# A change to a kernel

A Trainium2 kernel in Tile. Each change is traced through the code before it is run; then its result is given, and at the end why.

## The inputs

From the reference program:

~~~python
D_MODEL = 1024
BATCH = 1
SEQ = 1024
DEPTH = 2
GRID_W = 64
CTX_LEN = 256
HEAD_DIM = 64
ATTN_HEADS = (D_MODEL // 2) // HEAD_DIM
ATTN_KV_HEADS = 2
ATTN_WIDTH = ATTN_HEADS * HEAD_DIM
KV_WIDTH = ATTN_KV_HEADS * HEAD_DIM
Q_BLOCK = 128
ROPE_THETA = 10000.0
HG_DIM = 64
HG_HEADS = (D_MODEL // 4) // HG_DIM
HG_WIDTH = HG_HEADS * HG_DIM
HG_CHUNK = 64
F_MIN = 1e-30
FT_DIM = 64
FT_GROUPS = (D_MODEL // 4) // FT_DIM
FT_WIDTH = FT_GROUPS * FT_DIM
MIX_WIDTH = ATTN_WIDTH + HG_WIDTH + FT_WIDTH
PROJ_WIDTH = ATTN_WIDTH + 2 * KV_WIDTH + 5 * HG_WIDTH + FT_WIDTH
D_FF = 2816
CONV_W = 3
ALPHA = (2 * DEPTH) ** 0.25
BETA = (8 * DEPTH) ** -0.25
EPS = 1e-6
kernel_name = 'hymba_style_hgrn2_fnet_gqa_prefix_dit'
_drawn_inputs = setup_inputs
def setup_inputs(seed: int = 0) -> dict:
    key = jax.random.key(seed)
    ks = jax.random.split(key, 21)
    f32 = jnp.float32
    def nrm(k, shape, s):
        return jax.random.normal(k, shape, f32) * s
    return {
        'x': nrm(ks[0], (BATCH, SEQ, D_MODEL), 1.0),
        'c': nrm(ks[1], (BATCH, D_MODEL), 1.0),
        'ctx': nrm(ks[2], (BATCH, CTX_LEN, D_MODEL), 1.0),
        'c_ctx': nrm(ks[3], (D_MODEL,), 1.0),
        'w_ada': nrm(ks[4], (DEPTH, D_MODEL, 6 * D_MODEL), 0.5 * D_MODEL ** -0.5),
        'b_ada': nrm(ks[5], (DEPTH, 6 * D_MODEL), 0.02),
        'w_in': nrm(ks[6], (DEPTH, D_MODEL, PROJ_WIDTH), D_MODEL ** -0.5),
        'q_norm': 1.0 + nrm(ks[7], (DEPTH, HEAD_DIM), 0.02),
        'k_norm': 1.0 + nrm(ks[8], (DEPTH, HEAD_DIM), 0.02),
        'hg_lb': nrm(ks[9], (DEPTH, 2, HG_WIDTH), 0.5),
        'hg_norm': 1.0 + nrm(ks[10], (DEPTH, HG_DIM), 0.02),
        'ft_w': nrm(ks[11], (DEPTH, FT_GROUPS, FT_DIM, FT_DIM), FT_DIM ** -0.5),
        'w_out': nrm(ks[12], (DEPTH, MIX_WIDTH, D_MODEL), BETA * MIX_WIDTH ** -0.5),
        'ln1_g': 1.0 + nrm(ks[13], (DEPTH, D_MODEL), 0.02),
        'ln1_b': nrm(ks[14], (DEPTH, D_MODEL), 0.02),
        'w_up': nrm(ks[15], (DEPTH, D_MODEL, 2 * D_FF), D_MODEL ** -0.5),
        'conv_w': nrm(ks[16], (DEPTH, CONV_W, 2 * D_FF), CONV_W ** -0.5),
        'conv_b': nrm(ks[17], (DEPTH, 2 * D_FF), 0.02),
        'w_down': nrm(ks[18], (DEPTH, D_FF, D_MODEL), BETA * D_FF ** -0.5),
        'ln2_g': 1.0 + nrm(ks[19], (DEPTH, D_MODEL), 0.02),
        'ln2_b': nrm(ks[20], (DEPTH, D_MODEL), 0.02),
    }
def setup_inputs(seed=0):
    import zlib
    import numpy as np
    out = dict(_drawn_inputs(seed))
    spreads = {}
    factors = {'ctx': 8.0,
     'c_ctx': 8.0,
     'b_ada': 5.413,
     'q_norm': 8.0,
     'k_norm': 8.0,
     'hg_lb': 8.0,
     'hg_norm': 30.217,
     'conv_b': 8.0}
    for name, (base, spread) in spreads.items():
        noise = np.random.default_rng([zlib.crc32(name.encode()), seed]).standard_normal(out[name].shape)
        drawn = base * np.exp(spread * noise) if base else spread * noise
        out[name] = __import__('jax').numpy.asarray(drawn.astype(out[name].dtype))
    for name, factor in factors.items():
        out[name] = (out[name] * factor).astype(out[name].dtype)
    return out
~~~

## The kernel

This version passes the check below. Parts that the changes do not touch are left out, as marked.

~~~python
from contextlib import ExitStack, nullcontext
from itertools import chain, product
import numpy as np
import concourse.bass as bass
import concourse.tile as tile
from concourse import mybir
from concourse.masks import make_identity
from concourse._compat import with_exitstack
F32 = mybir.dt.float32
F32R = mybir.dt.float32r
I32 = mybir.dt.int32
AF = mybir.ActivationFunctionType
ALU = mybir.AluOpType
AX = mybir.AxisListType
PSUM = bass.MemoryType.PSUM
P = 128
D = 1024
KD = D // P
SEQ = 1024
CTX = 256
T = CTX + SEQ
NT = T // P
NCT = CTX // P
DEPTH = 2
HD = 64
NH = 8
HG = 4
DFF = 2816
NJ = DFF // P
ALPHA = (2 * DEPTH) ** 0.25
EPS = 1e-6
F_MIN = 1e-30
GRID_W = 64
ROPE_THETA = 10000.0
# ... lines 35 to 41 stand in the diff
P_BUFS = {512: 10, 256: 5}
AHEAD = {"qk": 50, "max": 50, "exp": 0, "pt": 0, "split": 0, "pv": 0}
SIDE = {"p1": (0, 0), "ft": (0, 0), "hg": (0, 0)}
C_Q, C_KV, C_HQ, C_HI, C_FF, C_FB, C_HG, C_FT = 0, 512, 768, 1024, 1280, 1536, 1792, 2048
def shape_constants():
    f32 = np.float32
    nf = HD // 4
    inv = np.power(f32(ROPE_THETA), -np.arange(nf, dtype=f32) / f32(nf)).astype(f32)
    tok = np.arange(SEQ)
    cos, sin = [], []
    for pos in (tok // GRID_W, tok % GRID_W):
        ang = (pos.astype(f32)[:, None] * inv).astype(f32)
        co, si = np.cos(ang).astype(f32), np.sin(ang).astype(f32)
        cos += [co, co]
        sin += [-si, si]
    out = {"k_cos": np.concatenate(cos, 1), "k_sin": np.concatenate(sin, 1)}
    for nm, n in (("x", SEQ), ("c", CTX)):
        h = n // 2
        nrm = 1.0 / np.sqrt(n * HD)
        a = 2 * np.pi * ((np.arange(h)[:, None] * np.arange(h)[None, :]) % n) / n
        out[f"k_ct_{nm}"] = (np.cos(a) * nrm).astype(f32)
        out[f"k_st_{nm}"] = (np.sin(a) * nrm).astype(f32)
        out[f"k_alt_{nm}"] = (np.where(np.arange(h) % 2 == 0, nrm, -nrm)).astype(f32)[None, :]
    a = 2 * np.pi * ((np.arange(HD)[:, None] * np.arange(HD)[None, :]) % HD) / HD
    z = np.zeros((HD, HD))
    out["k_cd"] = np.block([[np.cos(a), z], [z, np.cos(a)]]).astype(f32)
    out["k_sd"] = np.block([[np.sin(a), z], [z, np.sin(a)]]).astype(f32)
    s, t = np.arange(P)[:, None], np.arange(32)[None, :]
    out["k_mask"] = np.stack([(((s % 32) >> v) == ((t >> v) ^ 1)) for v in range(5)], 1).astype(np.int32)
    return out
@with_exitstack
def hybrid_backbone_kernel(ctx: ExitStack, tc: tile.TileContext, A: dict, out: bass.AP):
    nc = tc.nc
    def pool(name, bufs=1, **kw):
        return tc.tile_pool(name=name, bufs=bufs, reuse_waits="tile", **kw)
    const = ctx.enter_context(pool("const"))
    wp = ctx.enter_context(pool("wp"))
    sm = ctx.enter_context(pool("sm", 2))
    def ahead(what):
        return tc.high_priority(offset=AHEAD[what]) if AHEAD[what] else nullcontext()
    def f32(ap):
        return ap.bitcast(F32)
    def scratch(name, shape, dt=F32):
        return tc.dram_tile(shape, dt, name=name)
    ident = const.tile([P, P], F32, name="ident")
    make_identity(nc, ident)
    identr = const.tile([P, P], F32R, name="identr")
    nc.scalar.copy(identr, ident)
    zcol = const.tile([P, KD], F32, name="zcol")
    nc.vector.memset(zcol, 0.0)
    mhalf = const.tile([P, KD], F32, name="mhalf")
    nc.vector.memset(mhalf, -0.5)
    def rsqrt(o, x, eps):
        nc.gpsimd.tensor_scalar(out=o, in0=x, scalar1=eps, scalar2=None, op0=ALU.add)
        nc.gpsimd.tensor_tensor(out=o, in0=o, in1=mhalf[:, 0:o.shape[-1]], op=ALU.pow)
    def w_raw(src, shape, rp=None, nraw=2, tag="raw"):
        raw = (rp or wp).tile([P, 1024], F32, tag=tag, bufs=nraw, name="raw")
        v = raw.rearrange("p (a b) -> p a b", a=shape[0])
        nc.sync.dma_start(out=v, in_=src)
        return raw, v
    def w_split(src, shape, hp=None, tag="", bufs=3, eng=None, rp=None, nraw=2):
        raw, _ = w_raw(src, shape, rp, nraw)
        hp = hp or wp
        hi = hp.tile([P, 1024], F32R, tag="whi" + tag, bufs=bufs, name="whi")
        lo = hp.tile([P, 1024], F32R, tag="wlo" + tag, bufs=bufs, name="wlo")
        nc.scalar.copy(hi, raw)
        (eng or nc.gpsimd).tensor_tensor(out=lo, in0=raw, in1=f32(hi), op=ALU.subtract)
        return tuple(t.rearrange("p (a b) -> p a b", a=shape[0]) for t in (hi, lo))
    def w_stream(units):
        ahead = [w_split(*units[0])]
        for n in range(len(units)):
            if n + 1 < len(units):
                ahead.append(w_split(*units[n + 1]))
            yield ahead.pop(0)
    def mm3(o, a, b, start, stop):
# ... lines 117 to 153 left out
    def condition_columns(pp):
# ... lines 155 to 157 left out
        nc.scalar.activation(out=scol[:, :, 0], in_=cols["ccol"], func=AF.Silu)
        nc.scalar.activation(out=scol[:, :, 1], in_=cols["cccol"], func=AF.Silu)
    def parameter_columns(pp):
# ... lines 161 to 179 left out
        nc.scalar.activation(out=lbt, in_=lbt, func=AF.Exp)
        nc.vector.tensor_tensor(out=lb, in0=lbt[:, 0:4], in1=lbt[:, 4:8], op=ALU.add)
        nc.vector.reciprocal(out=lb, in_=lb)
        nc.vector.tensor_tensor(out=lb, in0=lb, in1=lbt[:, 4:8], op=ALU.mult)
        nc.vector.tensor_scalar(out=omlb, in0=lb, scalar1=-1.0, scalar2=1.0, op0=ALU.mult, op1=ALU.add)
# ... lines 185 to 187 left out
    def ada(l, i, u, rp, nraw, tag, bank):
        acc = psu([P, 256], "pada", bank)
        wsrc = A["w_ada"][l].rearrange("k (i g u n) -> i u k g n", i=3, g=4, u=2)
        for k in range(KD):
            _, raw = w_raw(wsrc[i, u, k * P:(k + 1) * P], (4, 256), rp, nraw, tag)
            for g in range(4):
                nc.tensor.matmul(acc[32 * g:32 * g + 32, :], lhsT=scol[:, k, :], rhs=raw[:, g, :],
# ... lines 195 to 203 left out
        nc.vector.tensor_tensor(out=row, in0=acc, in1=bias, op=ALU.add)
        dst = ada_d[l].rearrange("s (i g u n) -> i u s g n", i=3, g=4, u=2)
        for g in range(4):
            nc.sync.dma_start(out=dst[i, u, :, g, :], in_=row[32 * g:32 * g + 2, :])
# ... lines 208 to 219 left out
    def mod_cols(l, which, ln, s):
# ... lines 221 to 229 left out
        nc.vector.tensor_tensor(out=b, in0=bb, in1=a, op=ALU.mult)
        nc.vector.tensor_tensor(out=b, in0=b, in1=sh, op=ALU.add)
        nc.vector.tensor_tensor(out=a, in0=a, in1=g, op=ALU.mult)
# ... lines 233 to 239 left out
    def put_T(yt, dst, c0, pp, bufs=2, tag="u"):
        for half in range(2):
            t = transposed(yt, half, tag)
            st = pp.tile([P, 4, P], F32, tag="stT", bufs=bufs, name="stT")
            if half:
                nc.vector.tensor_copy(st, t.rearrange("p (q n) -> p q n", q=4))
            else:
                nc.scalar.copy(st, t.rearrange("p (q n) -> p q n", q=4))
            nc.sync.dma_start(
                out=dst[half * 512:(half + 1) * 512, c0:c0 + P].rearrange("(q p) n -> p q n", p=P), in_=st
            )
    def modulate(hi, lo, raw, src, cols, eng):
        a, b = cols
        nc.vector.tensor_scalar(out=raw, in0=src, scalar1=a, scalar2=b, op0=ALU.mult, op1=ALU.add)
        nc.scalar.copy(hi, raw)
# ... lines 255 to 264 left out
    BLK = [(0, CTX), (CTX, 512), (CTX + 512, 512)]
# ... lines 266 to 290 left out
    def project_xs(ww, hT, use, tiles, acc_tile, stages):
        wv = [next(ww), next(ww)]
        for i in tiles:
            b, o = blk_of(i)
            acc = acc_tile([P, 256], "pxs")
            for k in range(KD):
                w = wv[k // 4]
                mm3(acc, (hT[b][0][:, k, o:o + P], hT[b][1][:, k, o:o + P]),
                    (w[0][:, k % 4, :], w[1][:, k % 4, :]), k == 0, k == KD - 1)
            stages.push(use(i, acc))
            yield 2.7
    def project_ws(ww, hT, dst, blks, acc_tile, st, stages, block_first=False, keep=None):
        wv = {}
        for x, y in product(blks, range(2)) if block_first else product(range(2), blks):
            b, cc = (x, y) if block_first else (y, x)
            if cc not in wv:
                wv[cc] = next(ww)
            wh, wl = wv[cc]
            o, n = BLK[b]
            acc = acc_tile([P, 512], "pws")
            for k in range(KD):
                mm3(acc[:, 0:n], (wh[:, k, :], wl[:, k, :]), (hT[b][0][:, k, :], hT[b][1][:, k, :]),
# ... lines 313 to 315 left out
            t = st.tile([P, 512], F32, tag="ev", bufs=2, name="ev")
            if keep:
                keep(t[:, 0:n], acc[:, 0:n], cc)
            elif cc % 2:
                nc.vector.tensor_copy(t[:, 0:n], acc[:, 0:n])
            else:
                nc.scalar.copy(t[:, 0:n], acc[:, 0:n])
            nc.sync.dma_start(out=dst[cc, :, o:o + n], in_=t[:, 0:n])
            stages.push(None)
            yield 2.5e-3 * n
    def project_qkv(l, ww, hT, st, S, bg, tiles):
        xs_tiles = [i for i in tiles if l == 0 or i >= NCT]
        gq = st.tile([P, 2, HD], F32, name="gq")
        nc.sync.dma_start(out=gq[:, 0, :], in_=A["q_norm"][l, :].partition_broadcast(P))
        nc.sync.dma_start(out=gq[:, 1, :], in_=A["k_norm"][l, :].partition_broadcast(P))
        nc.vector.tensor_scalar(out=gq[:, 1, :], in0=gq[:, 1, :], scalar1=8.0, scalar2=None, op0=ALU.mult)
        def norm_rope(i, acc, nh, gi, tab):
            w = nh * HD
            av = acc.rearrange("p (h c) -> p h c", h=nh)
            sq = st.tile([P, 256], F32, tag="sq", bufs=1, name="sq")
            sv = sq[:, 0:w].rearrange("p (h c) -> p h c", h=nh)
            nc.scalar.activation(out=sv, in_=av, func=AF.Square)
            ss = st.tile([P, 4], F32, tag="ss", bufs=4, name="ss")
            nc.vector.tensor_reduce(out=ss[:, 0:nh], in_=sv, axis=AX.X, op=ALU.add)
            rsqrt(ss[:, 0:nh], ss[:, 0:nh], 64 * EPS)
            qa = st.tile([P, 256], F32, tag="qa", bufs=3, name="qa")
            qav = qa[:, 0:w].rearrange("p (h c) -> p h c", h=nh)
            if i < NCT:
                nc.vector.tensor_tensor(out=qav, in0=av, in1=gq[:, gi, None, :].to_broadcast([P, nh, HD]), op=ALU.mult)
            else:
                x = i - NCT
                qb = st.tile([P, 256], F32, tag="qb", bufs=2, name="qb")
                nc.vector.tensor_tensor(out=qav, in0=av, in1=tab[:, x, 0, None, :].to_broadcast([P, nh, HD]), op=ALU.mult)
                q5 = acc.rearrange("p (h a r f) -> p h a r f", h=nh, a=2, r=2)
                b5 = qb[:, 0:w].rearrange("p (h a r f) -> p h a r f", h=nh, a=2, r=2)
                s5 = tab[:, x, 1, :].rearrange("p (a r f) -> p a r f", a=2, r=2)
                for r in range(2):
                    nc.vector.tensor_tensor(
                        out=b5[:, :, :, r, :], in0=q5[:, :, :, 1 - r, :],
                        in1=s5[:, None, :, r, :].to_broadcast([P, nh, 2, 16]), op=ALU.mult)
                nc.vector.tensor_tensor(out=qa[:, 0:w], in0=qa[:, 0:w], in1=qb[:, 0:w], op=ALU.add)
            yield
            nc.vector.tensor_tensor(out=qav, in0=qav, in1=ss[:, 0:nh, None].to_broadcast([P, nh, HD]), op=ALU.mult)
            return qav
        def rope_table(gi, nm):
            tab = st.tile([P, SEQ // P, 2, HD], F32, tag="ropeg", bufs=2, name=nm)
            nc.sync.dma_start(out=tab[:, :, 0, :], in_=A["k_cos"].rearrange("(i p) c -> p i c", p=P))
            nc.sync.dma_start(out=tab[:, :, 1, :], in_=A["k_sin"].rearrange("(i p) c -> p i c", p=P))
            nc.gpsimd.tensor_tensor(
                out=tab[:, :, 0, :], in0=tab[:, :, 0, :],
                in1=gq[:, gi, None, :].to_broadcast([P, SEQ // P, HD]), op=ALU.mult)
            gv = gq[:, gi, :].rearrange("p (a r f) -> p a r f", a=2, r=2)
            tv = tab.rearrange("p i w (a r f) -> p i w a r f", a=2, r=2)
            for r in range(2):
                nc.gpsimd.tensor_tensor(
                    out=tv[:, :, 1, :, r, :], in0=tv[:, :, 1, :, r, :],
                    in1=gv[:, None, :, 1 - r, :].to_broadcast([P, SEQ // P, 2, 16]), op=ALU.mult)
            return tab
        KT, V = S["KT"], S["V"]
        ktab, qtab = rope_table(1, "ktab"), rope_table(0, "qtab")
        def started(g):
            next(g)
            return g
        def use_kv(i, acc):
            vv = acc[:, 128:256].rearrange("p (h c) -> p h c", h=2)
            nc.scalar.copy(V[:, i, :, 0, :], vv)
            nc.scalar.copy(V[:, i, :, 2, :], vv)
            nc.vector.tensor_tensor(out=V[:, i, :, 1, :], in0=vv, in1=f32(V[:, i, :, 0, :]), op=ALU.subtract)
            kr = yield from norm_rope(i, acc[:, 0:128], 2, 1, ktab)
            k3 = st.tile([P, 2, 3, HD], F32R, tag="k3", bufs=4, name="k3")
            nc.scalar.copy(k3[:, :, 0, :], kr)
            nc.vector.tensor_tensor(out=k3[:, :, 1, :], in0=kr, in1=f32(k3[:, :, 0, :]), op=ALU.subtract)
            nc.scalar.copy(k3[:, :, 2, :], kr)
            yield
            t = psu([P, 4, P], "pkt", "d")
            for h in range(2):
                for w in range(2):
                    nc.tensor.transpose(t[:, 2 * h + w, :].bitcast(F32R),
                                        in_=k3[:, h, w:w + 2, :].rearrange("p a c -> p (a c)"), identity=identr)
            nc.vector.tensor_copy(KT[:, :, i * P:(i + 1) * P], t)
        def use_q(half, i, acc):
            qr = yield from norm_rope(i, acc, 4, 0, qtab)
            s2 = st.tile([P, 4, 2, HD], F32R, tag="s2", bufs=4, name="s2")
            nc.scalar.copy(s2[:, :, 0, :], qr)
            nc.gpsimd.tensor_tensor(out=s2[:, :, 1, :], in0=qr, in1=f32(s2[:, :, 0, :]), op=ALU.subtract)
            yield
            t = psu([P, 4, P], "pqt", "d")
            for h in range(4):
                nc.tensor.transpose(t[:, h, :].bitcast(F32R), in_=s2[:, h, :, :].rearrange("p a c -> p (a c)"),
                                    identity=identr)
            qt = st.tile([P, 4, P], F32R, tag="qt", bufs=2, name="qt")
            nc.scalar.copy(qt, t)
            nc.sync.dma_start(out=S["QT"][i][:, 4 * half:4 * half + 4, :], in_=f32(qt))
        def forget(d):
            def keep(t, acc, cc):
                nc.scalar.activation(out=t, in_=acc, func=AF.Sigmoid)
                if l > 0:
                    lb, omlb = lbs
                    x = 2 * d + cc
                    nc.vector.tensor_scalar(out=t, in0=t, scalar1=omlb[:, x:x + 1], scalar2=lb[:, x:x + 1],
                                            op0=ALU.mult, op1=ALU.add)
                nc.vector.tensor_scalar(out=t, in0=t, scalar1=F_MIN, scalar2=None, op0=ALU.max)
            return keep
        def silu(t, acc, cc):
            nc.scalar.activation(out=t, in_=acc, func=AF.Sigmoid)
            nc.vector.tensor_tensor(out=t, in0=t, in1=acc, op=ALU.mult)
        stages = Stages()
        ws = lambda name, blks, keep: project_ws(ww, hT, S[name], blks, psu, st, stages, False, keep)
        xs = lambda use, tl: project_xs(ww, hT, lambda i, acc: started(use(i, acc)), tl, psu, stages)
        if l > 0:
            for _ in project_ws(ww, hT, S["hq"], (2, 1), psu, st, stages, True, silu):
                next(bg, None)
        for part in (xs(use_kv, tiles), xs(lambda i, acc: use_q(0, i, acc), xs_tiles),
                     xs(lambda i, acc: use_q(1, i, acc), xs_tiles), ws("sf", (0, 1, 2), forget(0)),
                     ws("sb", (0, 1, 2), forget(1))) + (() if l else (ws("hq", (0, 1, 2), silu),)):
            for _ in part:
                next(bg, None)
        stages.flush()
    def project_rest(l, ww, hT, st, S, psn):
        xs_tiles = range(NT) if l == 0 else range(NCT, NT)
# ... lines 436 to 449 stand in the diff
    def attention(l, S, ap, psn, finished):
        KT, V = S["KT"], S["V"]
        units = [(i, pr) for i in TILES if l == 0 or i >= NCT for pr in range(NH // 2)]
        state = {}
        def keys(i):
            return NCT if i < NCT else NT
        def score(i, pr):
            nk = keys(i)
            segs = [(s, min(512, nk * P - s)) for s in range(0, nk * P, 512)]
            ns = len(segs)
            if pr == 0:
                qt = ap.tile([P, NH, P], F32R, tag="qt", bufs=1, name="qt")
                nc.gpsimd.dma_start(out=qt, in_=S["QT"][i])
                su = ap.tile([P, NH, 3], F32, tag="su", bufs=2, name="su")
                state["q", i] = qt, su
            qt, su = state["q", i]
            kv = pr // 2
            ps2 = []
            for h in (2 * pr, 2 * pr + 1):
                mx = ap.tile([P, 4], F32, tag="mx", bufs=4, name="mx")
                sc, p = [], []
                for j, (s0, n) in enumerate(segs):
                    t = psn.tile([P, 512], F32, tag="s", bufs=3, name="ps_s")
                    with ahead("qk"):
                        nc.tensor.matmul(t[:, 0:n], lhsT=qt[:, h, :], rhs=KT[:, 2 * kv + 1, s0:s0 + n], start=True, stop=False)
                        nc.tensor.matmul(t[:, 0:n], lhsT=qt[:, h, :], rhs=KT[:, 2 * kv, s0:s0 + n], start=False, stop=True)
                    with ahead("max"):
                        nc.vector.tensor_reduce(out=mx[:, j:j + 1], in_=t[:, 0:n], axis=AX.X, op=ALU.max)
                    sc.append(t)
                with ahead("max"):
                    nc.vector.tensor_reduce(out=mx[:, 3:4], in_=mx[:, 0:ns], axis=AX.X, op=ALU.max, negate=True)
                for j, (s0, n) in enumerate(segs):
                    t = ap.tile([P, n], F32, tag=f"p{n}", bufs=P_BUFS[n], name="p")
                    with ahead("exp"):
                        nc.scalar.activation(out=t, in_=sc[j][:, 0:n], func=AF.Exp, bias=mx[:, 3:4],
                                             accum_out=su[:, h, j:j + 1])
                    p += [t[:, c:c + P] for c in range(0, n, P)]
                ps2.append(p)
                yield 0.84e-3 * nk * P
            state["p", i, pr] = ps2
            if pr == NH // 2 - 1:
                rs = ap.tile([P, NH], F32, tag="rs", bufs=2, name="rs")
                nc.vector.tensor_reduce(out=rs, in_=su[:, :, 0:ns], axis=AX.X, op=ALU.add)
                nc.vector.reciprocal(out=rs, in_=rs)
                t = psn.tile([P, 512], F32, tag="g", bufs=2, name="ps_rs")
                nc.tensor.transpose(t[0:NH, 0:P], in_=rs, identity=ident)
                rt = ap.tile([NH, P], F32, tag="rst", bufs=2, name="rst")
                nc.vector.tensor_copy(rt, t[0:NH, 0:P])
                nc.sync.dma_start(out=S["rs"][:, i * P:(i + 1) * P], in_=rt)
        def value(i, pr):
            nk = keys(i)
            kv = pr // 2
            ps2 = state.pop(("p", i, pr))
            o = psn.tile([P, 256], F32, tag="o", bufs=1, name="ps_o")
            for s2 in range(nk // 2):
                t = psn.tile([P, 2, 2, P], F32, tag="pt", bufs=2, name="ps_t")
                with ahead("pt"):
                    for ss in range(2):
                        for h in range(2):
                            nc.tensor.transpose(t[:, ss, h, :], in_=ps2[h][2 * s2 + ss], identity=ident)
                ph = ap.tile([P, 2, 256], F32R, tag="ph", bufs=2, name="ph")
                pl = ap.tile([P, 2, 256], F32R, tag="pl", bufs=2, name="pl")
                tv = t.rearrange("p s h n -> p s (h n)")
                with ahead("split"):
                    nc.scalar.copy(ph, tv)
                    nc.vector.tensor_tensor(out=pl, in0=tv, in1=f32(ph), op=ALU.subtract)
                with ahead("pv"):
                    for ss in range(2):
                        s = 2 * s2 + ss
                        nc.tensor.matmul(o, lhsT=V[:, s, kv, 1:3, :].rearrange("p a c -> p (a c)"), rhs=pl[:, ss, :],
                                         start=(s == 0), stop=False)
                        nc.tensor.matmul(o, lhsT=V[:, s, kv, 0:2, :].rearrange("p a c -> p (a c)"), rhs=ph[:, ss, :],
                                         start=False, stop=(s == nk - 1))
                yield 0.88
            oa = ap.tile([HD, 256], F32, tag="oa", bufs=1, name="oa")
            ob = ap.tile([HD, 256], F32, tag="ob", bufs=2, name="ob")
            nc.scalar.copy(oa, o[64:128, :])
            nc.vector.tensor_tensor(out=ob, in0=o[0:64, :], in1=oa, op=ALU.add)
            nc.sync.dma_start(
                out=S["mixA"][pr * P:(pr + 1) * P, i * P:(i + 1) * P].rearrange("(h v) n -> v h n", v=HD),
# ... lines 530 to 567 left out
    def fourier(l, S, fp, psn, stream):
# ... lines 569 to 595 left out
        for i in range(2):
            f = fp.tile([P, SEQ], F32, tag="f", bufs=2, name="f")
            nc.sync.dma_start(out=f[:, 0:n], in_=S["ft"][i, :, off:off + n])
# ... lines 599 to 609 left out
            nc.vector.tensor_scalar(out=altc[:, i, 2:3], in0=altc[:, i, 2:3], scalar1=fe[:, h:h + 1], scalar2=nrm,
                                    op0=ALU.add, op1=ALU.mult)
            for e, src in ((0, fe), (1, fo)):
# ... lines 613 to 616 left out
                nc.scalar.copy(at[:, 0:nk, e, i * P:(i + 1) * P], t[:, 0:h].rearrange("p (k c) -> p k c", c=P))
# ... lines 618 to 626 left out
        for e, c in ((0, "ct"), (1, "st")):
# ... lines 628 to 630 left out
        for i in range(2):
# ... lines 632 to 636 left out
            nc.scalar.copy(qs[:, 0:h], q[:, 0:h])
# ... lines 638 to 647 left out
            nc.sync.dma_start(out=S["mixF"][i * P:(i + 1) * P, off:off + n], in_=res[:, i, 0:n])
            yield 2.0
    def recurrence(l, S, gp2, gp, psum):
# ... lines 651 to 658 left out
        nc.vector.tensor_scalar(out=ghg, in0=ghg, scalar1=8.0, scalar2=None, op0=ALU.mult)
# ... lines 660 to 663 left out
        stz = [[gp2.tile([P, 2, P], F32, name=f"st{d}{b}") for b in range(2)] for d in range(2)]
# ... lines 665 to 675 left out
        def advance(st, first, tot, u, i):
            nst = stz[st][i % 2]
            old = stz[st][(i + 1) % 2]
            for c in range(2):
                for r in range(2):
# ... lines 681 to 683 left out
                    else:
                        nc.vector.scalar_tensor_tensor(out=nst[b, c, b], in0=old[b, c, b], scalar=tot[b, c:c + 1],
                                                       in1=u(c, r), op0=ALU.mult, op1=ALU.add)
# ... lines 687 to 689 left out
        def load_gates(b):
# ... lines 691 to 693 left out
            for d, t in ((0, sgc[:, 0]), (1, sgc[:, 1]), ("q", qc)):
                if t is not None:
                    nc.sync.dma_start(out=t[:, :, 0:n],
                                      in_=S["hq" if d == "q" else ("sf", "sb")[d]][:, :, o:o + n].rearrange("c p n -> p c n"))
            gates[b] = sgc, qc
        def pair_steps(i):
# ... lines 700 to 704 left out
            nc.sync.dma_start(out=vt, in_=S["hv"][i:i + 2].rearrange("i p c -> p i c"))
            q = qc[:, :, o:o + 2 * P] if need_o else None
            W = gp.tile([P, 4, 2, 2 * P], F32, tag="W", bufs=2, name="W")
            nc.vector.tensor_scalar(out=W[:, 2:4], in0=sg, scalar1=-1.0, scalar2=1.0, op0=ALU.mult, op1=ALU.add)
            tv = sg.rearrange("p d c (b r) -> p d c b r", r=2)
            if need_o:
                kc = gp.tile([P, 2, 2 * P], F32, tag="kc", bufs=2, name="kc")
                nc.gpsimd.tensor_tensor(out=kc, in0=W[:, 2], in1=W[:, 3], op=ALU.add)
                for d in range(2):
                    nc.gpsimd.tensor_tensor(out=W[:, d], in0=q, in1=sg[:, d], op=ALU.mult)
# ... lines 715 to 717 left out
                for e, t in enumerate(scores(lambda p, c, o: kc[p, c, o:o + 32], 32, lambda p, c, o: q[p, c, o:o + 32])):
                    nc.scalar.copy(near[:, e], t)
                yield 0.6
            for v in range(NLEV):
# ... lines 722 to 724 left out
                if need_o:
                    if h < 32:
                        kc = gp.tile([P, 2, 2 * P], F32, tag="kc", bufs=2, name="kc")
                        k5 = kc.rearrange("p c (b r h) -> p c b r h", r=2, h=h)
                        for r in range(2):
                            nc.scalar.copy(k5[:, :, :, r, :], W5[:, 2 + r, :, :, r, :])
# ... lines 731 to 740 left out
                    for e, t in enumerate(ts):
# ... lines 742 to 745 left out
                        elif h == 32:
                            nc.scalar.copy(next_[:, e], t)
                        else:
                            for b in (0, 64):
                                nc.scalar.copy(at[b:b + 64, e, :, :, 64 - b:128 - b], t[b:b + 64])
                    if h == 32:
                        for b in range(0, P, 32):
                            for src, o in ((near, b), (next_, b ^ 32)):
                                nc.vector.tensor_copy(at[b:b + 32, :, :, :, o:o + 32], src[b:b + 32])
                    yield 0.6
                for (w, side, d) in ((0, 1, 0), (1, 0, 1), (3, 1, 1), (2, 0, 0)):
                    if w < 2 and not need_o:
                        continue
                    eng = nc.vector if w == 0 else nc.gpsimd
                    w5 = W5[:, w, :, :, side, :]
                    eng.tensor_tensor(out=w5, in0=w5, in1=tv[:, d, :, :, 1 - side, None].to_broadcast([P, 2, nb, h]), op=ALU.mult)
                tot = gp.tile([P, 2, 2, P], F32, tag="tot", bufs=3, name="tot")
                nc.vector.tensor_tensor(out=tot[:, :, :, 0:nb], in0=tv[:, :, :, :, 0], in1=tv[:, :, :, :, 1], op=ALU.mult)
                if nb > 2:
                    tv = tot[:, :, :, 0:nb].rearrange("p d c (b r) -> p d c b r", r=2)
                yield 0.2
            if need_o:
                nc.scalar.copy(a2all[:, :, i * P:(i + 2) * P], W[:, 1])
            for x in range(2):
                xs = slice(x * P, (x + 1) * P)
                t = pg([P, 4, P], "pkt")
                for d in range(2):
                    for c in range(2):
                        nc.tensor.transpose(t[:, 2 * d + c, :], in_=W[:, 2 + d, c, xs], identity=ident)
                kt = gp.tile([P, 4, P], F32, tag="kt", bufs=1, name="kt")
                nc.scalar.copy(kt, t)
                yield 0.6
                if need_o:
                    t = pg([P, HG, HD], "po")
                    st = stf[0]
                    for c in range(2):
                        if st is not None:
                            nc.tensor.matmul(t[:, 2 * c:2 * c + 2, :], lhsT=W[:, 0, c, xs], rhs=st[:, c, :],
                                             start=True, stop=False)
                        for e in range(2):
                            hh = 2 * c + e
                            nc.tensor.matmul(t[:, hh, :], lhsT=at[:, e, x, c, :], rhs=vt[:, x, hh * HD:(hh + 1) * HD],
                                             start=(st is None), stop=(st is None or e == 1))
                    nc.scalar.copy(opart[:, i + x, :], t.rearrange("p h c -> p (h c)"))
                t = pg([P, 2, 2, P], "pu2")
                for d in range(2):
                    for c in range(2):
                        nc.tensor.matmul(t[:, d, c, :], lhsT=kt[:, 2 * d + c, :], rhs=vt[:, x, c * P:(c + 1) * P],
                                         start=True, stop=True)
                stf[0] = advance(0, stf[0] is None, tot[:, 0, :, x], lambda c, r: t[64 * r:64 * r + 64, 0, c, 64 * r:64 * r + 64],
                                 i + x)
                for r in range(2):
                    pb = slice(64 * r, 64 * r + 64)
                    nc.scalar.copy(ub[pb, i + x], t[pb, 1, :, pb])
                nc.vector.tensor_copy(totb[:, i + x, :], tot[:, 1, :, x])
                yield 2.1
        waiting = list(range(0, NT, 2))
        live = []
        while live or waiting:
            if waiting and (not live or len(live) < 2 and live[-1][1] >= HG_STAGGER):
                i = waiting.pop(0)
                if blk_of(i)[0] not in gates:
                    load_gates(blk_of(i)[0])
                live.append([pair_steps(i), 0.0])
            for g in list(live):
                c = next(g[0], None)
                if c is None:
                    live.remove(g)
                else:
                    g[1] += c
                    yield c
        stb = [None, 0]
        def back_head(i):
            gt = None
            if l == 0 or i >= NCT:
# ... lines 821 to 827 stand in the diff
                        nc.tensor.matmul(t[:, 2 * c:2 * c + 2, :], lhsT=a2all[:, c, i * P:(i + 1) * P], rhs=stb[0][:, c, :],
                                         start=True, stop=True)
                    nc.vector.tensor_tensor(out=opart[:, i, :], in0=opart[:, i, :], in1=t.rearrange("p h c -> p (h c)"), op=ALU.add)
            stb[0] = advance(1, stb[0] is None, totb[:, i, :], lambda c, r: ub[64 * r:64 * r + 64, i, c, :], stb[1])
            stb[1] += 1
            if gt is not None:
                ov = opart[:, i, :].rearrange("p (h c) -> p h c", h=HG)
                sq = gp2.tile([P, HG, HD], F32, tag="sq", bufs=2, name="sq")
                nc.scalar.activation(out=sq, in_=ov, func=AF.Square)
                ss = gp2.tile([P, HG], F32, tag="ss", bufs=2, name="ss")
                nc.vector.tensor_reduce(out=ss, in_=sq, axis=AX.X, op=ALU.add)
                rsqrt(ss, ss, 64 * EPS)
                for hh in range(HG):
                    nc.vector.scalar_tensor_tensor(out=ov[:, hh, :], in0=ov[:, hh, :], scalar=ss[:, hh:hh + 1], in1=ghg,
                                                   op0=ALU.mult, op1=ALU.mult)
                nc.gpsimd.tensor_tensor(out=gt, in0=gt, in1=opart[:, i, :], op=ALU.mult)
            return gt
        def back_tail(gt, hi, lo):
            t = pg([P, 2, P], "pr")
            for c in range(2):
                nc.tensor.transpose(t[:, c, :], in_=gt[:, c * P:(c + 1) * P], identity=ident)
            nc.scalar.copy(hi, t)
            nc.vector.tensor_tensor(out=lo, in0=t, in1=f32(hi), op=ALU.subtract)
        S["back"] = back_head, back_tail
    def bcast_row(pp, src, nm, tag, scale=None):
        t = pp.tile([P, D], F32, tag=tag, bufs=1, name=nm)
        nc.sync.dma_start(out=t, in_=src.partition_broadcast(P))
        if scale is not None:
            nc.scalar.mul(t, t, scale)
        return t
    def post_half(pp, r, acc, half, g, bufs=2):
        sl = slice(half * 512, half * 512 + 512)
        tmp = pp.tile([P, 512], F32, tag="tmp", bufs=bufs, name="tmp")
        nc.vector.tensor_tensor(out=tmp, in0=acc, in1=g[:, sl], op=ALU.mult)
        nc.vector.tensor_tensor(out=r[:, sl], in0=r[:, sl], in1=tmp, op=ALU.add)
    def load_resid(pp, src, ga, ba, bufs=4, after=None, engs=None):
        r = pp.tile([P, D], F32, tag="r", bufs=bufs, name="r")
        if after is not None:
            nc.scalar.copy(r[:, 0:1], after)
        nc.sync.dma_start(out=r, in_=src)
        if ga is None:
            nc.scalar.mul(r, r, ALPHA)
        else:
            e0, e1 = engs or (nc.gpsimd, nc.gpsimd)
            e0.tensor_tensor(out=r, in0=r, in1=ga, op=ALU.mult)
            e1.tensor_tensor(out=r, in0=r, in1=ba, op=ALU.add)
        return r
    def run(steps):
        for _ in steps:
            pass
    def normalise(pp, r, bn=None):
        run(normalise_steps(pp, r, bn))
    def normalise_steps(pp, r, bn=None, after=None):
        if bn is None:
            bn = pp.tile([P, 2, 6], F32, tag="bn", bufs=3, name="bn")
            for half in range(2):
                nc.vector.bn_stats(out=bn[:, half, :], in_=r[:, half * 512:half * 512 + 512])
        mv = pp.tile([P, 2], F32, tag="mv", bufs=3, name="mv")
        nc.vector.bn_aggr(out=mv, in_=bn.rearrange("p a b -> p (a b)"))
        rstd = pp.tile([P, 1], F32, tag="rstd", bufs=3, name="rstd")
        rsqrt(rstd, mv[:, 1:2], EPS)
        yield
        nb = pp.tile([P, 1], F32, tag="nb", bufs=3, name="nb")
        if after is not None:
            nc.scalar.copy(nb, after())
        nc.vector.tensor_scalar(out=nb, in0=mv[:, 0:1], scalar1=rstd, scalar2=-1.0, op0=ALU.mult, op1=ALU.mult)
        nc.scalar.activation(out=r, in_=r, func=AF.Identity, scale=rstd, bias=nb)
    def out_tile(l, i, S, pa, late, wo, src, y1, yT):
        cs = slice(i * P, (i + 1) * P)
        head, tail = S["back"]
        gt = head(i)
        if src is None:
            return
        mr = pa.tile([P, 6, P], F32, tag="mr", bufs=2, name="mr")
        nc.sync.dma_start(out=mr[:, 4:6, :], in_=S["mixF"][:, cs].rearrange("(k p) n -> p k n", p=P))
        nc.sync.dma_start(out=mr[:, 0:4, :], in_=S["mixA"][:, cs].rearrange("(k p) n -> p k n", p=P))
        rb = pa.tile([P, 4, P], F32, tag="rb", bufs=1, name="rb")
        rsrc = S["rs"].rearrange("(k e) n -> e k n", e=2)
        for e in range(2):
            nc.sync.dma_start(out=rb[64 * e:64 * e + 64], in_=rsrc[e][:, cs].partition_broadcast(64))
        nc.vector.tensor_tensor(out=mr[:, 0:4, :], in0=mr[:, 0:4, :], in1=rb, op=ALU.mult)
        mh = pa.tile([P, KD, P], F32R, tag="mh", bufs=2, name="mh")
        ml = pa.tile([P, KD, P], F32R, tag="ml", bufs=2, name="ml")
        nc.scalar.copy(mh[:, 0:6, :], mr)
        nc.vector.tensor_tensor(out=ml[:, 0:6, :], in0=mr, in1=f32(mh[:, 0:6, :]), op=ALU.subtract)
        yield
        tail(gt, mh[:, 6:8, :], ml[:, 6:8, :])
# ... lines 915 to 959 left out
    def conv(l, j, part, o, u):
        n = o.shape[-1]
        c = part * NJ + j
        nc.scalar.activation(out=o, in_=u[:, 1:1 + n], func=AF.Identity,
                             scale=convw[l][1][:, c:c + 1], bias=convb[l][:, c:c + 1])
        for tap in (0, 2):
            nc.vector.scalar_tensor_tensor(out=o, in0=u[:, tap:tap + n], scalar=convw[l][tap][:, c:c + 1], in1=o,
                                           op0=ALU.mult, op1=ALU.add)
    def ffn_up(l, blk, fp, h, w, deferred):
        n = blk[4]
        actr = fp.tile([P, NJ, n], F32, tag="actr", bufs=1, name="actr")
        for j in range(NJ):
# ... lines 972 to 977 left out
            nc.scalar.activation(out=cv[1], in_=cv[1], func=AF.Silu)
            nc.vector.tensor_tensor(out=actr[:, j, :], in0=cv[0], in1=cv[1], op=ALU.mult)
        return actr
    HALF = SEQ // 2
    def h_pair(hp, nm):
        return tuple(hp.tile([P, 4, HALF], F32R, name=nm + x) for x in "hl")
    def load_quarter(rp, yT, t0, k, cols, tag, bufs, eng=None):
# ... lines 985 to 987 left out
        if eng is nc.scalar:
            nc.scalar.activation(out=r, in_=r, func=AF.Identity, scale=a, bias=b)
        else:
            nc.vector.tensor_scalar(out=r, in0=r, scalar1=a, scalar2=b, op0=ALU.mult, op1=ALU.add)
        return r
    def split_to(pair, k, src, eng):
        hi, lo = (t[:, k, :] for t in pair)
        nc.scalar.copy(hi, src)
# ... lines 996 to 1014 left out
    def up_product(w, b, bank):
        acc = psu([P, HALF], "pu", bank)
        for k in range(4):
            mm3(acc, tuple(t[:, k, :] for t in w), tuple(t[:, k, :] for t in b), k == 0, k == 3)
        return acc
    def up_early(l, j, h, rp, tag, parked):
# ... lines 1021 to 1023 left out
        nc.scalar.copy(p1, up_product(wa, h["B11"], "u"))
# ... lines 1025 to 1028 left out
    def up_weights(l, fp):
# ... lines 1030 to 1045 left out
        def splits(todo):
            for n, (j, nm) in enumerate(todo):
# ... lines 1048 to 1053 left out
                nc.scalar.copy(hi, src)
# ... lines 1055 to 1058 left out
    def up_all(l, fp, todo, ws, h, parked, act, bg):
# ... lines 1060 to 1065 left out
        def add(o, x, y, op=ALU.add):
            nc.vector.tensor_tensor(out=o, in0=x, in1=y, op=op)
        def gate(j):
            for t0 in (HALF, 0):
                cv = []
                for part in (1, 0):
                    o = fp.tile([P, HALF], F32, tag=f"cv{part}", bufs=2, name=f"cv{part}")
                    conv(l, j, part, o, U[part][:, t0:t0 + HALF + 2])
                    if part:
                        nc.scalar.activation(out=o, in_=o, func=AF.Silu)
                    cv.append(o)
                nc.vector.tensor_tensor(out=cv[1], in0=cv[1], in1=cv[0], op=ALU.mult)
                nc.sync.dma_start(out=act[j, :, t0:t0 + HALF], in_=cv[1])
        for j, a, b in todo:
# ... lines 1080 to 1092 left out
            if a == "A11":
                nc.scalar.copy(p1, t)
            for o, dst, x, y, op, after in sums:
                if o not in got and all(n in got for n in (x, y) + after):
                    add(dst, got[x], got[y], op)
                    got[o] = dst
# ... lines 1099 to 1102 left out
            if a == ORDER[-1][0]:
                if j < NJ - 1:
                    gate(j)
        return lambda: gate(NJ - 1)
# ... lines 1107 to 1110 left out
    def down_operands(l, f1, f2, f3, act):
# ... lines 1112 to 1152 left out
        def split(pool_a, tag, bufs, src, eng):
            hi, lo = (pool_a.tile([P, 1024], F32R, tag=t + tag, bufs=bufs, name=t)[:, 0:src.shape[-1]] for t in ("whi", "wlo"))
            nc.scalar.copy(hi, src)
# ... lines 1156 to 1162 left out
    def down_all(l, fp, fa, ops, ready, y1, rows, finish, deferred, halfway):
# ... lines 1164 to 1166 left out
        def add(o, x, y, op=ALU.add):
# ... lines 1168 to 1172 left out
        def post(i, cs, eng, direct=False):
            for half, c in enumerate(cs):
                if c is not None:
# ... lines 1176 to 1179 left out
                    eng.tensor_tensor(out=o, in0=c, in1=rows()[2][:, sl], op=ALU.mult)
# ... lines 1181 to 1183 left out
        def combine(p, m, c):
            later, earlier = NCT + 4 + m, NCT + m
            if p == "P1":
                nc.scalar.copy(p1[m], c)
# ... lines 1188 to 1251 left out
    def ffn_down(l, blk, fp, fx, act, w, y1, rows, finish):
# ... lines 1253 to 1258 left out
        for half in range(2):
            accs = [psu([P, 512], "pd", "d") for _ in range(nt)]
            tail = []
            for j2 in range(NJ // 2):
                wd = w(A["w_down"][l, j2 * 256:(j2 + 1) * 256, half * 512:half * 512 + 512].rearrange(
                    "(k p) c -> p k c", p=P), (2, 512))
                for jj in range(2):
# ... lines 1266 to 1268 left out
                    nc.scalar.copy(ah, act(j))
# ... lines 1270 to 1291 left out
    def first_tiles(hT, mcols, pp):
        for i in range(NT):
# ... lines 1294 to 1298 left out
            for half in range(2):
                t = transposed(xt, half)
                for q in range(4):
                    k = 4 * half + q
                    v = t[:, q * P:(q + 1) * P]
                    if half:
                        nc.scalar.activation(out=raw[:, k, :], in_=v, func=AF.Identity, scale=a[:, k:k + 1], bias=c[:, k:k + 1])
                    else:
                        nc.vector.tensor_scalar(out=raw[:, k, :], in0=v, scalar1=a[:, k:k + 1], scalar2=c[:, k:k + 1],
                                                op0=ALU.mult, op1=ALU.add)
            hi, lo = (t[:, :, o:o + P] for t in hT[b])
            nc.scalar.copy(hi, raw)
# ... lines 1311 to 1322 left out
    for l in range(DEPTH):
        last = l == DEPTH - 1
        streams = (0, 1) if l == 0 else (0,)
        S = {
            "hq": scratch(f"hq{l}", [2, P, T]), "sf": scratch(f"sf{l}", [2, P, T]), "sb": scratch(f"sb{l}", [2, P, T]),
            "ft": scratch(f"ft{l}", [2, P, T]), "hv": scratch(f"hv{l}", [NT, P, 256]), "gate": scratch(f"gate{l}", [NT, P, 256]),
# ... lines 1329 to 1332 left out
        ww = w_stream((hqu if l else []) + [u for c0 in (C_KV, C_Q, C_Q + 256) for u in xs_units(l, c0)] + ws_units(l, C_FF)
# ... lines 1334 to 1337 left out
        hTp = hs.enter_context(pool(f"hT{l}", side=side_a))
        att_s = ExitStack()
        kvp = att_s.enter_context(pool(f"kv{l}", side=side_b))
        S["KT"] = kvp.tile([P, 4, T], F32R, name="KT")
        S["V"] = kvp.tile([P, NT, 2, 3, HD], F32R, name="V")
        with pool(f"p1a{l}", side=side_a) as st:
            if l == 0:
                hT = [hT_tiles(hTp, b) for b in range(len(BLK))]
                bg = chain(first_tiles(hT, mcols, st), ada_all(0, [(i, u) for i in (1, 2) for u in range(2)], st, 4, "araw"))
                for _ in range(NCT + 1):
                    next(bg)
            else:
                hT = [hT_tiles(hTp, 0), hT_tiles(hTp, 1), hT2]
                bg = groups(2, chain(*(load_hT(hT[b], st, xT, b, mcols[1 if b == 0 else 0]) for b in (1, 0))))
            project_qkv(l, ww, hT, st, S, bg, list(range(NT)) if l == 0 else X1T + X0T + CT)
# ... lines 1353 to 1359 left out
        att = attention(l, S, ap, psn, finished)
        att_total = 8 * 32.0 + (24.0 if l == 0 else 0.0)
        with pool(f"p1b{l}", side=side_a) as st:
            interleave(att, project_rest(l, ww, hT, st, S, psn), att_total * P1_SHARE, 131.0 if l == 0 else 95.0, SIDE["p1"])
# ... lines 1364 to 1375 left out
        with pool(f"ftp{l}", side=side_a) as fp:
            for g in streams:
                interleave(att, fourier(l, S, fp, psn, g), att_total * FT_SHARE, 24.0, SIDE["ft"])
# ... lines 1379 to 1383 left out
        rec = recurrence(l, S, gp2, gp, psum)
        interleave(att, rec, att_total * HG_SHARE, 60.0 if l == 0 else 55.0, SIDE["hg"])
# ... lines 1386 to 1388 left out
        gens = [out_tile(l, i, S, p3a, late, wo, resid(i) if l == 0 or i >= NCT else None, y1, yT) for i in TILES]
# ... lines 1390 to 1466 left out
        with pool(f"ffw{l}", side=side_a) as fw, pool(f"ffn{l}", side=side_a) as fp:
# ... lines 1468 to 1478 left out
            def finish(i, r, bn, after=None):
# ... lines 1480 to 1484 left out
                def scale_and_store():
                    for eng, sl in ((nc.gpsimd, slice(0, 384)), (nc.vector, slice(384, D))):
                        eng.tensor_tensor(out=r[:, sl], in0=r[:, sl], in1=row["go"][:, sl], op=ALU.mult)
# ... lines 1488 to 1495 left out
            xs, hs2 = ExitStack(), ExitStack()
            f3.append(xs.enter_context(pool(f"dn3{l}", side=side_a)))
            blk = (1, 0, CTX, 0, CTX)
            hc = []
            def halfway():
                xs.close()
# ... lines 1502 to 1540 left out
~~~

## The check

Each version is built for the chip and then run in the instruction-level simulator with its race detector on. The run must end, and the outputs must be finite and agree with the reference within bounds. A version can fail by a data race, a semaphore race, a deadlock, NaN or inf, wrong values, a read of memory that it has not written, or a refusal by the build. The simulator fills memory that was never written with NaN and refuses most reads of bytes that still belong to an earlier tile. Tile gives a tile its slot at its first write; tiles of one tag take their slots in the order in which the code first writes them, while other ready work may be reordered; a deadlock over slots is found when the kernel is built.

## Change 1, to the kernel above

~~~diff
--- before.py
+++ after.py
@@ -35,7 +35,7 @@
 NLEV = 7
 P1_SHARE = 0.45
 FT_SHARE = 0.03
-HG_SHARE = 0.5
+HG_SHARE = 0.3
 HG_STAGGER = 4.0
 P3_FILL = 10.0
 EARLY = 6
@@ -436,14 +436,20 @@
         stages = Stages()
         def acc_tile(shape, nm):
             return psn.tile(shape, F32, tag="g", bufs=2, name=nm)
-        def keep(dst):
+        def keep(dst, silu):
             def use(i, acc):
-                t = st.tile([P, 512], F32, tag="ev", bufs=2, name="ev")
-                nc.scalar.copy(t[:, 0:256], acc)
-                nc.sync.dma_start(out=dst[i], in_=t[:, 0:256])
+                t = st.tile([P, 512], F32, tag="ev", bufs=2, name="ev")[:, 0:256]
+                if silu:
+                    nc.scalar.activation(out=t, in_=acc, func=AF.Exp, scale=-1.0)
+                    nc.vector.tensor_scalar(out=t, in0=t, scalar1=1.0, scalar2=None, op0=ALU.add)
+                    nc.vector.reciprocal(out=t, in_=t)
+                    nc.vector.tensor_tensor(out=t, in0=t, in1=acc, op=ALU.mult)
+                else:
+                    nc.scalar.copy(t, acc)
+                nc.sync.dma_start(out=dst[i], in_=t)
             return use
         ws = lambda name, blks: project_ws(ww, hT, S[name], blks, acc_tile, st, stages)
-        xs = lambda name, tiles: project_xs(ww, hT, keep(S[name]), tiles, acc_tile, stages)
+        xs = lambda name, tiles: project_xs(ww, hT, keep(S[name], name == "gate"), tiles, acc_tile, stages)
         yield from xs("gate", xs_tiles)
         yield from xs("hv", range(NT))
         yield from ws("ft", (0, 1, 2) if l == 0 else (1, 2))
@@ -821,7 +827,6 @@
                 gt = gp2.tile([P, 256], F32, tag="gt", bufs=3, name="gt")
                 nc.scalar.copy(gt[:, 0:1], opart[:, NT - 1, 0:1])
                 nc.sync.dma_start(out=gt, in_=S["gate"][i])
-                nc.scalar.activation(out=gt, in_=gt, func=AF.Silu)
                 if stb[0] is not None:
                     t = pg([P, HG, HD], "pob")
                     for c in range(2):
~~~

### Trace

1. The hunks, in order.
   - `HG_SHARE` goes from 0.5 to 0.3. It scales the attention quota passed to `interleave` beside `recurrence`. No buffer or shape changes.
   - `keep(dst)` becomes `keep(dst, silu)`. Its tile is `[P, 512]`, tag "ev", bufs 2, now sliced at once to `[:, 0:256]`. With `silu` set, a ScalarE Exp reads PSUM `acc`, and three VectorE operations follow, the last of which reads `acc` again. Otherwise the old copy runs. The DMA writes `dst[i]`.
   - `xs` passes `name == "gate"`, so only `S["gate"]` takes the new branch.
   - `back_head` drops the in-place ScalarE Silu on `gt`, `[P, 256]`, tag "gt", bufs 3.

2. Share of attention. Layer 0 has `att_total` = 8 * 32 + 24 = 280. The planned shares are 0.45 * 280 = 126 beside `project_rest`, 8.4 for each of two fourier streams, and now 84 instead of 140 beside `recurrence`. The sum falls from 282.8 to 226.8, so about 53 units of attention may be left. Layer 1 has 256: 115.2 + 7.7 + 76.8 = 199.7, against 250.9 before. So the planned shares of layer 1 already fell about 5 short of its nominal 256, and layer 0's total was nominal. Do the unfinished units still run before their `mixA` columns are read? The `out_tile` generators are built with `att` still live and `finished` was passed to `attention`, while the code that drives them lies in lines 1390 to 1466, which are left out. The printed lines show neither a loss nor a cycle. This stays an unseen risk, not a finding.

3. Slots of "ev". `use` takes one "ev" tile per trip. The first trip of layer 0 is i=0, the second i=1, and the third, i=2, needs the slot whose last reader is the DMA of i=0. The release depends on all accessors of that tile, and the DMA depends on nothing later, so it finishes. Trip i=9 is the same. `project_ws` uses the same tag with shape `[P, 512]`, so slot size is unchanged. The slice happens before the first write and refers to the same tile, and every one of the 256 columns written is the range stored. Closed.

4. PSUM. `acc` is tag "g", bufs 2, `[P, 256]` F32, 1 KiB padded to one bank. It is now held through Exp, add, reciprocal and multiply. Could this close a slot cycle? The four operations wait only for `acc`, `t` and their predecessors; none asks for another "g" tile. The next "g" writer waits for the multiply. Attention's `ps_rs` shares tag "g", yet its consumers are a copy and a DMA. No cycle follows. ScalarE and VectorE read the bank one after the other through the dependence on `t`. Closed by `in0=t, in1=acc`.

5. Operand legality. The multiply has one SBUF input and one PSUM input, so the limit of one PSUM tensor input on VectorE holds. All outputs are fp32 in SBUF. Exp with an immediate scale is an ordinary ACTIVATE, and the kernel already uses Exp. The neighbours are dependent operations on VectorE, which Tile orders with its semaphores.

6. Who writes and reads the gate. `yield from xs("gate", xs_tiles)` stores tiles 0 to 9 in layer 0 and 2 to 9 in layer 1. `back_head` loads `S["gate"][i]` under `if l == 0 or i >= NCT`, the same set. There is one Silu before storing and none after loading, so it is applied once. The placeholder write `nc.scalar.copy(gt[:, 0:1], ...)` is overwritten by the DMA, as before. The next reader is `nc.gpsimd.tensor_tensor(out=gt, in0=gt, in1=opart[:, i, :])`, which now depends directly on the DMA. The removed activation carried no explicit wait. Closed.

7. The algebra. t = exp(-x), then 1 + t, then 1/(1 + t), then times x: this is x * sigmoid(x), Silu. The Trainium skill (ScalarE: Activation LUTs) gives exp an error up to about 165 ULP, about 2e-5 relative, which is small. For large positive x, t goes to 0 and the result is x.

8. Large negative x. fp32 exp overflows above about 88.7, so how negative can `acc` be? Layer 0 includes the context tiles i=0 and 1. `first_tiles` forms `raw = v * a + c` from the transposed tile. The printed residual path scales its source by ALPHA with no first normalisation. Lines 1294 to 1298, which load `xt`, are left out; taking `xt` as the raw input is an inference from the absent layer norm parameters before block 1.
   - `ctx` has factor 8, so the standard deviation is 8.
   - `c_ctx` has factor 8. Silu of 8n has mean square near 0.5 * 64 = 32, rms 5.6. With `w_ada` at 0.5 * D^-0.5, a modulation scale has deviation about 2.8.
   - `a` is then about 1 + 2.8n, rms 3.0, and the modulated context is 8 * 3.0, about 24 rms.
   - `w_in` has deviation D^-0.5 with D = 1024, so a gate value also has deviation about 24.

9. Count of extremes. Two context tiles give 256 * 256 = 65536 gate values. The limit 88.7 is 88.7 / 24 = 3.7 deviations, a one-sided probability near 1e-4, so about 7 values lie below -88.7. The most negative is expected near -4.3 * 24, about -103. For it `nc.scalar.activation(out=t, in_=acc, func=AF.Exp, scale=-1.0)` asks for exp(103), which exceeds fp32 and gives inf. The x tiles have modulation near 1.1 rms and reach only single digits.

10. What follows the inf? inf + 1 = inf, the reciprocal is 0, and 0 times -103 is -0, close to the true Silu. So the final output could remain finite and correct. The inf nevertheless stands in `t` after the Exp, and in the add after it. Nothing clamps x before the Exp. The replaced Silu had no such intermediate, and `silu` in `project_qkv` uses Sigmoid, which is bounded. Attention's Exp has `bias=mx[:, 3:4]`, the negated maximum, so its argument never exceeds 0. This is the only Exp here on an unbounded argument of that size.

11. Weighing. Slots, banks, names and legality close. The attention remainder rests on unseen lines. The fault met first is the overflow in the gate Exp on a context tile of layer 0: an inf on the way, independent of schedule, provided the context enters unnormalised. If only final outputs counted, the reciprocal would hide it. The forecast is a failure by inf at that activation.

Verdict before the run: it produces NaN or inf (chance of passing: 29 in 100).

### Result

The version produced NaN or inf.

~~~text
NonfiniteError: dt.float32@pxs_3061_set:[[256, 128], [1, 256]]_acted has 3 nonfinite elements, 0.0091552734375%
~~~

## Trying a fix

Steps 9 and 10 found it. The message's `pxs` is the `acc` that the gate Exp reads; 3 of its 128 * 256 = 32768 results, 0.00916 %, are nonfinite. A repair must bound x from below before that Exp, since the reciprocal comes too late.

~~~diff
--- before.py
+++ after.py
@@ -441,5 +441,6 @@
                 t = st.tile([P, 512], F32, tag="ev", bufs=2, name="ev")[:, 0:256]
                 if silu:
-                    nc.scalar.activation(out=t, in_=acc, func=AF.Exp, scale=-1.0)
+                    nc.vector.tensor_scalar(out=t, in0=acc, scalar1=-80.0, scalar2=None, op0=ALU.max)
+                    nc.scalar.activation(out=t, in_=t, func=AF.Exp, scale=-1.0)
                     nc.vector.tensor_scalar(out=t, in0=t, scalar1=1.0, scalar2=None, op0=ALU.add)
                     nc.vector.reciprocal(out=t, in_=t)
~~~

Exp now sees at most 80, so its result stays near 5.5e34, and the reciprocal near 1.8e-35 is a normal fp32 number. Multiplied by the unclamped `acc` it differs from the true Silu by about 1e-33 only. The added VectorE read of PSUM asks for no further slot. What could still fail is hidden behind the first fault: the smaller `HG_SHARE` leaves more attention to left-out lines, where a slot cycle or a stale read might show. Chance of passing: 88 in 100.

The patched version passed the check.

The run confirms that bounding the argument ends the nonfinite values and that no second fault shows in the simulator; the patched version was not run on a chip. The patch cures the fault with the Exp form and `HG_SHARE = 0.3` kept. It adds one VectorE operation per gate tile. The sentence before the patch that a repair must bound x is too strict: the Sigmoid form, as in `silu` of `project_qkv`, would remove the Exp and its inf without a bound. It was not run here, and it would give up the Exp form. `HG_SHARE` had no run of its own.

## Why change 1 failed

The rule that decides the case is the check's, as the message's `_acted` shows: the result of an activation must be finite, even where the final quotient would hide it. Before the change, one `AF.Silu` on the loaded `gt` exposed no exp to the kernel as a separate result. By IEEE arithmetic 1/inf times `acc` would be -0. Neither the run nor the printed lines show what the table exp gives for a finite argument past overflow, or VectorE's reciprocal for inf, so harm on a chip is unclear.

The trace in hindsight. The forecast was right. Steps 8 and 9 decided it; their estimate of about 7 values over two tiles is consistent with 3 in one.
Step 4 has two slips, both harmless. "The next "g" writer waits for the multiply": with `bufs=2` there is a second slot, so the next writer need not wait for this multiply. `ps_rs` "consumers are a copy and a DMA": only `tensor_copy(rt, t[0:NH, 0:P])` reads it; the DMA reads `rt`.
Step 8 guessed from left-out lines that `xt` is raw context; the count supports it. Step 2's attention remainder also rests on left-out lines; the patched version keeps `HG_SHARE = 0.3` and passes, which settles that doubt for the simulator.

To carry over. When a built-in Silu or Sigmoid is rewritten as exp, add and reciprocal, bound the exp argument from the spreads of the inputs, and count every intermediate against fp32 overflow even where the final quotient would be finite.
